# A change to a kernel

A Trainium2 kernel in Tile. Each change is traced through the code before it is run; then its result is given, and at the end why.

## The inputs

From the reference program:

~~~python
D_MODEL = 2048
BATCH = 1
SEQ = 512
DEPTH = 1
EPS = 1e-6
GM_HEADS = 8
GM_HEAD_DIM = 128
GM_W = GM_HEADS * GM_HEAD_DIM
GM_CHUNK = 128
ML_HEADS = 4
ML_QK_DIM = 128
ML_V_DIM = 256
ML_QK_W = ML_HEADS * ML_QK_DIM
ML_W = ML_HEADS * ML_V_DIM
ML_CHUNK = 128
ML_CONV = 4
MIX_W = GM_W + ML_W
SPLITS = [GM_W, GM_W, ML_QK_W, ML_QK_W, ML_W, ML_W, ML_HEADS, ML_HEADS]
PROJ_W = sum(SPLITS)
PEER_HEADS = 8
PEER_QDIM = 128
PEER_HALF = PEER_QDIM // 2
N_KEYS = 128
N_EXPERTS = N_KEYS * N_KEYS
PEER_TOPK = 16
PEER_TOKENS = 128
kernel_name = "hymba_gmlp_mlstm_peer_layer"
_drawn_inputs = setup_inputs
def setup_inputs(seed: int = 0) -> dict:
    key = jax.random.key(seed)
    ks = jax.random.split(key, 24)
    f32 = jnp.float32
    nrm = lambda k, shp, s: jax.random.normal(k, shp, f32) * s
    gain = lambda k, n: 1.0 + 0.02 * jax.random.normal(k, (n,), f32)
    tri = jnp.tril(jnp.ones((GM_CHUNK, GM_CHUNK), f32))
    return {
        "x": jax.random.normal(ks[0], (BATCH, SEQ, D_MODEL), f32),
        "norm1_g": gain(ks[1], D_MODEL),
        "w_in": nrm(ks[2], (D_MODEL, PROJ_W), D_MODEL ** -0.5),
        "gm_vnorm_g": gain(ks[3], GM_W),
        "w_spatial": nrm(ks[4], (GM_HEADS, GM_CHUNK, GM_CHUNK), 0.5 * GM_CHUNK ** -0.5) * tri,
        "b_spatial": 1.0 + 0.01 * jax.random.normal(ks[5], (GM_HEADS, GM_CHUNK), f32),
        "ml_conv_w": nrm(ks[6], (ML_CONV, 2 * ML_QK_W), ML_CONV ** -0.5),
        "ml_conv_b": nrm(ks[7], (2 * ML_QK_W,), 0.01),
        "ml_b_i": nrm(ks[8], (ML_HEADS,), 0.1),
        "ml_b_f": jnp.linspace(3.0, 6.0, ML_HEADS, dtype=f32) + nrm(ks[9], (ML_HEADS,), 0.1),
        "gm_out_g": gain(ks[10], GM_W),
        "ml_out_g": gain(ks[11], ML_W),
        "w_out": nrm(ks[12], (MIX_W, D_MODEL), MIX_W ** -0.5),
        "norm2_g": gain(ks[13], D_MODEL),
        "peer_wq": nrm(ks[14], (D_MODEL, PEER_HEADS * PEER_QDIM), D_MODEL ** -0.5),
        "peer_k1": nrm(ks[15], (PEER_HEADS, N_KEYS, PEER_HALF), PEER_HALF ** -0.5),
        "peer_k2": nrm(ks[16], (PEER_HEADS, N_KEYS, PEER_HALF), PEER_HALF ** -0.5),
        "peer_u": nrm(ks[17], (N_EXPERTS, D_MODEL), D_MODEL ** -0.5),
        "peer_v": nrm(ks[18], (N_EXPERTS, D_MODEL), (PEER_HEADS * PEER_TOPK) ** -0.5),
        "final_g": gain(ks[19], D_MODEL),
    }
def setup_inputs(seed=0):
    import zlib
    import numpy as np
    out = dict(_drawn_inputs(seed))
    spreads = {}
    factors = {'gm_vnorm_g': 64.0,
     'b_spatial': 64.0,
     'ml_conv_b': 8.0,
     'ml_b_i': 64.0,
     'gm_out_g': 19.48,
     'ml_out_g': 18.525,
     'norm2_g': 32.398,
     'final_g': 8.401}
    for name, (base, spread) in spreads.items():
        noise = np.random.default_rng([zlib.crc32(name.encode()), seed]).standard_normal(out[name].shape)
        drawn = base * np.exp(spread * noise) if base else spread * noise
        out[name] = __import__('jax').numpy.asarray(drawn.astype(out[name].dtype))
    for name, factor in factors.items():
        out[name] = (out[name] * factor).astype(out[name].dtype)
    return out
~~~

## The kernel

This version passes the check below.

~~~python
from contextlib import ExitStack
import concourse.bass as bass
import concourse.tile as tile
from concourse import mybir
from concourse._compat import with_exitstack
from concourse.masks import make_identity
F32 = mybir.dt.float32
F32R = mybir.dt.float32r
I32 = mybir.dt.int32
U32 = mybir.dt.uint32
AF = mybir.ActivationFunctionType
ALU = mybir.AluOpType
AX = mybir.AxisListType
PSUM = bass.MemoryType.PSUM
P = 128
T = 512
NT = T // P
D = 2048
KD = D // P
EPS = 1e-6
GH = 8
MH = 4
MV = 256
NP = 8
KP = KD // NP
TOPK = 16
NEG = -3.0e38
BIG = 1.0e30
KSCALE = float(P) ** -0.5
@with_exitstack
def layer(ctx, tc, a, out, dbg=None):
    nc = tc.nc
    dbg = dbg or {}
    def row_bc(src, n):
        return bass.AP(tensor=src.tensor, offset=src.offset, ap=[[0, P], [1, n]])
    def pool(stack, name, bufs=1, side="left"):
        return stack.enter_context(tc.tile_pool(name=name, bufs=bufs, side=side, reuse_waits="tile"))
    keep = pool(ctx, "keep")
    tiny = pool(ctx, "tiny", 4)
    wstack = ExitStack()
    W = {"pool": pool(wstack, "wpool"), "raw": 4, "part": 2}
    ps = ctx.enter_context(tc.tile_pool(name="ps", bufs=4, space=PSUM))
    def bank(tag, name):
        return ps.tile([P, 512], F32, tag=tag, name=name)
    def rstd(dst, ssq, n):
        m = ssq.shape[-1]
        v = tiny.tile([P, 32], F32, tag="rs_v", name="rs_v")[:, :m]
        r = tiny.tile([P, 32], F32, tag="rs_r", name="rs_r")[:, :m]
        t = tiny.tile([P, 32], F32, tag="rs_t", name="rs_t")[:, :m]
        nc.vector.tensor_scalar(v, ssq, 1.0 / n, EPS, op0=ALU.mult, op1=ALU.add)
        nc.scalar.activation(r, v, AF.Sqrt)
        nc.vector.reciprocal(r, r)
        nc.vector.tensor_tensor(t, r, r, op=ALU.mult)
        nc.vector.tensor_tensor(t, t, v, op=ALU.mult)
        nc.vector.tensor_scalar(t, t, -0.5, 1.5, op0=ALU.mult, op1=ALU.add)
        nc.vector.tensor_tensor(dst, r, t, op=ALU.mult)
    def split(src, hi, lo):
        nc.scalar.activation(hi, src, AF.Copy)
        nc.vector.tensor_tensor(lo, src, hi.bitcast(F32), op=ALU.subtract)
    def weight_piece(src, w=KP * 512):
        raw = W["pool"].tile([P, KP * 512], F32, tag="raw", name="raw", bufs=W["raw"])[:, :w]
        hi = W["pool"].tile([P, KP * 512], F32R, tag="whi", name="whi", bufs=W["part"])[:, :w]
        lo = W["pool"].tile([P, KP * 512], F32R, tag="wlo", name="wlo", bufs=W["part"])[:, :w]
        if len(src.shape) == 3:
            j = src.shape[1]
            raw, hi, lo = [z.rearrange("p (j d) -> p j d", j=j) for z in (raw, hi, lo)]
        nc.sync.dma_start(raw, src)
        split(raw, hi, lo)
        return hi, lo
    def mm3(o, sh, sl, mh, ml, start, stop):
        nc.tensor.matmul(o, sh, mh, start=start, stop=False)
        nc.tensor.matmul(o, sh, ml, start=False, stop=False)
        return nc.tensor.matmul(o, sl, mh, start=False, stop=stop)
    ident = keep.tile([P, P], F32, name="ident")
    make_identity(nc, ident)
    zero = keep.tile([P, P], F32, name="zero")
    nc.vector.memset(zero, 0.0)
    tri = keep.tile([P, P], F32, name="tri")
    nc.gpsimd.affine_select(out=tri, in_=zero, pattern=[[1, P]], compare_op=ALU.is_ge,
                            fill=BIG, base=0, channel_multiplier=-1)
    th_stack, xs_stack = ExitStack(), ExitStack()
    tp = pool(th_stack, "tp", side="right")
    Th = tp.tile([P, KD, T], F32R, name="Th")
    Tl = tp.tile([P, KD, T], F32R, name="Tl")
    xp = pool(xs_stack, "xp", side="right")
    with ExitStack() as fx:
        fp = pool(fx, "front", side="right")
        f2 = pool(fx, "front2", 2, side="right")
        g1 = fp.tile([P, KD], F32, name="g1")
        nc.sync.dma_start(g1, a["g1"])
        small = {}
        for n in ("gm_b", "conv_w", "conv_b", "b_if", "g_out", "wsT"):
            small[n] = fp.tile(list(a[n].shape), F32, name=n)
        nc.gpsimd.dma_start(small["b_if"], a["b_if"])
        pg = bank("sm", "pg")
        for j in range(8):
            if j % 4 == 0:
                hi, lo = weight_piece(a["w_gate"][j // 4])
            xr = W["pool"].tile([P, 2, T], F32, tag="raw", name="raw", bufs=W["raw"])
            nc.sync.dma_start(xr, a["xT"][:, 2 * j:2 * j + 2, :])
            for q in range(2):
                k = 2 * j + q
                nc.scalar.activation(Th[:, k, :], xr[:, q, :], AF.Copy, scale=g1[:, k:k + 1])
                nc.vector.scalar_tensor_tensor(Tl[:, k, :], xr[:, q, :], g1[:, k:k + 1], Th[:, k, :].bitcast(F32),
                                               op0=ALU.mult, op1=ALU.subtract)
                c = slice((k % 8) * P, (k % 8 + 1) * P)
                mm3(pg, hi[:, c], lo[:, c], Th[:, k, :], Tl[:, k, :], k == 0, k == KD - 1)
        sq1 = fp.tile([P, NT], F32, name="sq1")
        for t2 in range(2):
            xn = fp.tile([P, 2, D], F32, tag="hm", name="xn")
            for t in range(2):
                nc.sync.dma_start(xn[:, t, :], a["x"][(2 * t2 + t) * P:(2 * t2 + t + 1) * P, :])
                nc.scalar.activation(xn[:, t, :], xn[:, t, :], AF.Square,
                                     accum_out=sq1[:, 2 * t2 + t:2 * t2 + t + 1])
        for n in ("gm_b", "conv_w", "conv_b", "g_out", "wsT"):
            nc.gpsimd.dma_start(small[n], a[n])
        gv = fp.tile([P, 1024], F32, name="gv")
        nc.gpsimd.dma_start(gv, row_bc(a["gm_v"], 1024))
        wsT = small["wsT"]
        nc.gpsimd.affine_select(out=wsT, in_=wsT, pattern=[[0, GH], [1, P]], compare_op=ALU.is_ge,
                                fill=0.0, base=0, channel_multiplier=-1)
        r1 = fp.tile([P, NT], F32, name="r1")
        rstd(r1, sq1, D)
        pr = bank("sm", "pr")
        for t in range(NT):
            nc.tensor.matmul(pr[:, t * P:(t + 1) * P], r1[:, t:t + 1].to_broadcast([P, P]), ident,
                             start=True, stop=True)
        rbc = fp.tile([P, T], F32, name="rbc")
        nc.vector.tensor_copy(rbc, pr)
        b_if = small["b_if"]
        rows = fp.tile([4, 8, T], F32, tag="vg", name="rows")
        ig, xf, e, u, ln, t1, b, msk = [rows[:, n, :] for n in range(8)]
        M = fp.tile([4, T], F32, name="M")
        ai = fp.tile([4, T], F32, name="ai")
        nc.vector.tensor_tensor(ig, pg[0:4, :], rbc[0:4, :], op=ALU.mult)
        nc.vector.tensor_scalar(ig, ig, b_if[:, 0:1], None, op0=ALU.add)
        nc.vector.tensor_tensor(xf, pg[32:36, :], rbc[32:36, :], op=ALU.mult)
        nc.vector.tensor_scalar(xf, xf, b_if[:, 1:2], None, op0=ALU.add)
        nc.scalar.activation(e, xf, AF.Abs)
        nc.scalar.activation(e, e, AF.Exp, scale=-1.0)
        nc.vector.tensor_scalar(u, e, 1.0, None, op0=ALU.add)
        nc.scalar.activation(ln, u, AF.Ln)
        nc.vector.tensor_scalar(t1, u, 1.0, None, op0=ALU.subtract)
        nc.vector.tensor_tensor(t1, e, t1, op=ALU.subtract)
        nc.vector.reciprocal(u, u)
        nc.vector.tensor_tensor(t1, t1, u, op=ALU.mult)
        nc.vector.tensor_tensor(ln, ln, t1, op=ALU.add)
        nc.vector.tensor_scalar(xf, xf, -1.0, 0.0, op0=ALU.mult, op1=ALU.max)
        lf = xf
        nc.vector.tensor_tensor(lf, xf, ln, op=ALU.add)
        nc.vector.tensor_scalar(lf, lf, -1.0, None, op0=ALU.mult)
        nc.vector.memset(msk, 1.0)
        for c in range(NT):
            nc.vector.memset(msk[:, c * P:c * P + 1], 0.0)
        nc.vector.tensor_tensor_scan(b, msk, lf, initial=0.0, op0=ALU.mult, op1=ALU.add)
        aa = ig
        nc.vector.tensor_tensor(aa, ig, b, op=ALU.subtract)
        mp = fp.tile([4, NT + 1], F32, name="mp")
        nc.vector.memset(mp[:, 0:1], 0.0)
        for c in range(NT):
            s = slice(c * P, (c + 1) * P)
            nc.vector.tensor_tensor_scan(M[:, s], aa[:, s], aa[:, s], initial=mp[:, c:c + 1],
                                         op0=ALU.max, op1=ALU.max)
            l = (c + 1) * P - 1
            nc.vector.tensor_tensor(mp[:, c + 1:c + 2], b[:, l:l + 1], M[:, l:l + 1], op=ALU.add)
            nc.scalar.activation(ai[:, s], M[:, s], AF.Exp, scale=-1.0, bias=mp[:, c:c + 1])
        mt = b
        nc.vector.tensor_tensor(mt, b, M, op=ALU.add)
        pc = bank("sm", "pc")
        for c in range(NT):
            for n, src in enumerate((aa, mt)):
                o = (2 * c + n) * 4
                nc.tensor.matmul(pc[:, o:o + 4], src[:, c * P:(c + 1) * P], ident[0:4, 0:4],
                                 start=True, stop=True)
        cols = fp.tile([P, NT, 2, 4], F32, name="cols")
        nc.vector.tensor_copy(cols.rearrange("p a b c -> p (a b c)"), pc[:, 0:32])
        floor = fp.tile([P, NT, 4], F32, name="floor")
        nc.scalar.activation(floor, cols[:, :, 1, :], AF.Exp, scale=-1.0)
        qk = xp.tile([P, 8, T], F32, tag="sA", name="qk")
        for ch in range(2):
            pq = [bank("mm", f"pq{ch}_{i}") for i in range(4)]
            for j in range(NP):
                hi, lo = weight_piece(a["w_in"][ch, j])
                for i in range(4):
                    for q in range(KP):
                        k = KP * j + q
                        c = slice(q * 512 + i * P, q * 512 + (i + 1) * P)
                        mm3(pq[i], hi[:, c], lo[:, c], Th[:, k, :], Tl[:, k, :], k == 0, k == KD - 1)
            for i in range(4):
                ct = 4 * ch + i
                pre = f2.tile([P, 3 + T], F32, tag="pre", name="pre")
                nc.vector.memset(pre[:, 0:3], 0.0)
                nc.vector.tensor_tensor(pre[:, 3:], pq[i], rbc, op=ALU.mult)
                cv = f2.tile([P, T], F32, tag="cv", name="cv")
                w = small["conv_w"]
                nc.vector.tensor_scalar(cv, pre[:, 0:T], w[:, ct, 0:1], None, op0=ALU.mult)
                for j in range(1, 4):
                    nc.vector.scalar_tensor_tensor(cv, pre[:, j:j + T], w[:, ct, j:j + 1], cv,
                                                   op0=ALU.mult, op1=ALU.add)
                nc.scalar.activation(qk[:, ct, :], cv, AF.Silu, bias=small["conv_b"][:, ct:ct + 1])
                if ch == 1:
                    nc.vector.tensor_scalar(qk[:, ct, :], qk[:, ct, :], KSCALE, None, op0=ALU.mult)
        def project(ch, evac):
            pn = [bank("mm", f"pn{ch}_{t}") for t in range(NT)]
            for j in range(NP):
                hi, lo = weight_piece(a["w_in"][ch, j])
                for t in range(NT):
                    for q in range(KP):
                        k = KP * j + q
                        c = slice(q * 512, (q + 1) * 512)
                        s = slice(t * P, (t + 1) * P)
                        mm3(pn[t], Th[:, k, s], Tl[:, k, s], hi[:, c], lo[:, c], k == 0, k == KD - 1)
            for t in range(NT):
                evac(t, pn[t])
        mv = xp.tile([P, NT, MH, MV + 1], F32, tag="sB", name="mv")
        for t in range(NT):
            nc.vector.memset(mv[:, t, :, MV:MV + 1], 1.0)
        for hf in range(2):
            def ev(t, p, hf=hf):
                nc.vector.tensor_scalar(mv[:, t, 2 * hf:2 * hf + 2, 0:MV], p.rearrange("p (h v) -> p h v", h=2),
                                        r1[:, t:t + 1], None, op0=ALU.mult)
            project(2 + hf, ev)
        hm = fp.tile([P, NT, 1024], F32, tag="hm", name="hm")
        Cs = fp.tile([P, MH, MV + 1], F32, name="Cs")
        for c in range(NT):
            s = slice(c * P, (c + 1) * P)
            l = P - 1
            mb = bank("sm", f"mb{c}")
            ab = bank("sm", f"ab{c}")
            for h in range(MH):
                sel = ident[0:4, h:h + 1].to_broadcast([4, P])
                nc.tensor.matmul(mb[:, h * P:(h + 1) * P], sel, M[:, s], start=True, stop=True)
                nc.tensor.matmul(ab[:, h * P:(h + 1) * P], sel, ai[:, s], start=True, stop=True)
            mbv = mb.rearrange("p (h t) -> p h t", h=MH)
            abv = ab.rearrange("p (h t) -> p h t", h=MH)
            E = f2.tile([P, MH, P], F32, tag="E", name="E")
            for h in range(MH):
                nc.vector.scalar_tensor_tensor(E[:, h, :], mbv[:, h, :], cols[:, c, 0, h:h + 1], tri,
                                               op0=ALU.subtract, op1=ALU.max)
            nc.scalar.activation(E, E, AF.Exp, scale=-1.0)
            if c > 0:
                qa = f2.tile([P, MH, P], F32, tag="qa", name="qa")
                nc.vector.tensor_tensor(qa, qk[:, 0:4, s], abv, op=ALU.mult)
                ac = f2.tile([P, MH], F32, tag="ac", name="ac")
                nc.vector.tensor_copy(ac, abv[:, :, l])
            pS = bank("sm", f"pS{c}")
            for h in range(MH):
                nc.tensor.matmul(pS[:, h * P:(h + 1) * P], qk[:, 4 + h, s], qk[:, h, s], start=True, stop=True)
            sT = f2.tile([P, MH, P], F32, tag="sT", name="sT")
            nc.vector.tensor_tensor(sT, pS.rearrange("p (h t) -> p h t", h=MH), E, op=ALU.mult)
            if c < NT - 1:
                pk = bank("sm", f"pk{c}")
                for h in range(MH):
                    nc.tensor.transpose(pk[:, h * P:(h + 1) * P], qk[:, 4 + h, s], ident)
                kw = f2.tile([P, MH, P], F32, tag="kw", name="kw")
                for h in range(MH):
                    nc.vector.tensor_scalar(kw[:, h, :], pk[:, h * P:(h + 1) * P], E[:, h, l:l + 1], None,
                                            op0=ALU.mult)
            for h in range(MH):
                pn = bank("sm", f"pn{c}_{h}")[:, 0:MV + 1]
                nc.tensor.matmul(pn, sT[:, h, :], mv[:, c, h, :], start=True, stop=c == 0)
                if c > 0:
                    nc.tensor.matmul(pn, qa[:, h, :], Cs[:, h, :], start=False, stop=True)
                dn = tiny.tile([P, 2], F32, tag="dn", name="dn")
                nc.vector.tensor_copy(dn[:, 0:1], pn[:, MV:MV + 1])
                nc.vector.scalar_tensor_tensor(dn[:, 1:2], dn[:, 0:1], -1.0, floor[:, c, h:h + 1],
                                               op0=ALU.mult, op1=ALU.max)
                nc.vector.tensor_tensor(dn[:, 0:1], dn[:, 0:1], dn[:, 1:2], op=ALU.max)
                nc.vector.reciprocal(dn[:, 1:2], dn[:, 0:1])
                nc.vector.tensor_scalar(hm[:, c, h * MV:(h + 1) * MV], pn[:, 0:MV], dn[:, 1:2], None, op0=ALU.mult)
                if c < NT - 1:
                    pC = bank("sm", f"pC{c}_{h}")[:, 0:MV + 1]
                    nc.tensor.matmul(pC, kw[:, h, :], mv[:, c, h, :], start=True, stop=True)
                    if c == 0:
                        nc.scalar.activation(Cs[:, h, :], pC, AF.Copy)
                    else:
                        nc.vector.scalar_tensor_tensor(Cs[:, h, :], Cs[:, h, :], ac[:, h:h + 1], pC,
                                                       op0=ALU.mult, op1=ALU.add)
        vg = fp.tile([P, NT, 1024], F32, tag="vg", name="vg")
        sqv = fp.tile([P, NT, 2], F32, name="sqv")
        for hf in range(2):
            def ev(t, p, hf=hf):
                o = vg[:, t, hf * 512:(hf + 1) * 512]
                nc.scalar.activation(o, p, AF.Gelu_apprx_tanh, scale=r1[:, t:t + 1])
                nc.scalar.activation(f2.tile([P, T], F32, tag="cv", name="cv"), o, AF.Square, accum_out=sqv[:, t, hf:hf + 1])
            project(4 + hf, ev)
        sv1 = fp.tile([P, NT], F32, name="sv1")
        nc.vector.tensor_tensor(sv1, sqv[:, :, 0], sqv[:, :, 1], op=ALU.add)
        rv = fp.tile([P, NT], F32, name="rv")
        rstd(rv, sv1, 1024)
        for t in range(NT):
            nc.vector.scalar_tensor_tensor(vg[:, t, :], vg[:, t, :], rv[:, t:t + 1], gv, op0=ALU.mult, op1=ALU.mult)
        for h in range(GH):
            px = bank("sm", f"px{h}")
            d = slice(h * P, (h + 1) * P)
            for t in range(NT):
                nc.tensor.matmul(px[:, t * P:(t + 1) * P], wsT[:, h, :], vg[:, t, d], start=True, stop=True)
            nc.vector.tensor_scalar(vg[:, :, d], px.rearrange("p (t d) -> p t d", t=NT),
                                    small["gm_b"][:, h:h + 1], None, op0=ALU.add)
        def head_norm(y, hf, nh, nm):
            w = 512 // nh
            o = hf * 512
            sq = fp.tile([P, NT, nh], F32, name=f"sq_{nm}{hf}")
            for t in range(NT):
                for h in range(nh):
                    nc.scalar.activation(f2.tile([P, T], F32, tag="cv", name="cv")[:, 0:w],
                                         y[:, t, o + h * w:o + (h + 1) * w], AF.Square, accum_out=sq[:, t, h:h + 1])
            rr = fp.tile([P, NT, nh], F32, name=f"rr_{nm}{hf}")
            rstd(rr.rearrange("p a b -> p (a b)"), sq.rearrange("p a b -> p (a b)"), w)
            for h in range(nh):
                for t in range(NT):
                    v = y[:, t, o + h * w:o + (h + 1) * w]
                    nc.vector.tensor_scalar(v, v, rr[:, t, h:h + 1], None, op0=ALU.mult)
        for hf in range(2):
            def ev(t, p, hf=hf):
                o = vg[:, t, hf * 512:(hf + 1) * 512]
                uu = f2.tile([P, 512], F32, tag="cv", name="cv")
                nc.scalar.activation(uu, p, AF.Gelu_apprx_tanh, scale=r1[:, t:t + 1])
                nc.vector.tensor_tensor(o, o, uu, op=ALU.mult)
            project(6 + hf, ev)
            head_norm(vg, hf, 4, "gm")
        for hf in range(2):
            def ev(t, p, hf=hf):
                o = hm[:, t, hf * 512:(hf + 1) * 512]
                uu = f2.tile([P, 512], F32, tag="cv", name="cv")
                nc.scalar.activation(uu, p, AF.Sigmoid, scale=r1[:, t:t + 1])
                nc.vector.tensor_tensor(o, o, uu, op=ALU.mult)
            project(8 + hf, ev)
            head_norm(hm, hf, 2, "ml")
        for k in range(KD):
            y = (vg, hm)[k // 8]
            d = slice((k % 8) * P, (k % 8 + 1) * P)
            py = bank("sm", f"py{k}")
            for t in range(NT):
                nc.tensor.transpose(py[:, t * P:(t + 1) * P], y[:, t, d], ident)
            go = small["g_out"][:, k:k + 1]
            nc.scalar.activation(Th[:, k, :], py, AF.Copy, scale=go)
            nc.vector.scalar_tensor_tensor(Tl[:, k, :], py, go, Th[:, k, :].bitcast(F32),
                                           op0=ALU.mult, op1=ALU.subtract)
        xa = xp.tile([P, 2, D], F32, tag="sA", name="xa")
        xb = xp.tile([P, 2, D], F32, tag="sB", name="xb")
        xs = [xa[:, 0, :], xa[:, 1, :], xb[:, 0, :], xb[:, 1, :]]
        sq2 = keep.tile([P, NT, 4], F32, name="sq2")
        for t in range(NT):
            nc.gpsimd.dma_start(xs[t], a["x"][t * P:(t + 1) * P, :])
        for ch in range(4):
            po = [bank("mm", f"po{ch}_{t}") for t in range(NT)]
            for j in range(NP):
                hi, lo = weight_piece(a["w_out"][ch, j])
                for t in range(NT):
                    for q in range(KP):
                        k = KP * j + q
                        c = slice(q * 512, (q + 1) * 512)
                        s = slice(t * P, (t + 1) * P)
                        mm3(po[t], Th[:, k, s], Tl[:, k, s], hi[:, c], lo[:, c], k == 0, k == KD - 1)
            for t in range(NT):
                o = xs[t][:, ch * 512:(ch + 1) * 512]
                nc.vector.tensor_tensor(o, po[t], o, op=ALU.add)
                nc.scalar.activation(f2.tile([P, T], F32, tag="cv", name="cv"), o, AF.Square,
                                     accum_out=sq2[:, t, ch:ch + 1])
        if "x2" in dbg:
            for t in range(NT):
                nc.sync.dma_start(dbg["x2"][t * P:(t + 1) * P, :], xs[t])
    eidx = keep.tile([P, P], I32, name="eidx")
    gate0 = keep.tile([P, P], F32, name="gate0")
    x2d = [tc.dram_tile([P, D], F32, name=f"x2d{t}") for t in range(NT)]
    h2d = tc.dram_tile([P, D], F32, name="h2d")
    with ExitStack() as mx:
        mid = pool(mx, "mid", side="right")
        g2c = mid.tile([P, KD], F32, name="g2c")
        nc.gpsimd.dma_start(g2c, a["g2c"])
        ss2 = mid.tile([P, NT], F32, name="ss2")
        r2 = mid.tile([P, NT], F32, name="r2")
        nc.vector.tensor_reduce(ss2, sq2, axis=AX.X, op=ALU.add)
        rstd(r2, ss2, D)
        for t in range(NT):
            dg = mid.tile([P, P], F32, name="dg", bufs=2)
            nc.vector.tensor_scalar(dg, ident, r2[:, t:t + 1], None, op0=ALU.mult)
            for kb in range(4):
                pt = bank("sm", f"pt{t}_{kb}")
                s = slice(t * P, (t + 1) * P)
                for q in range(4):
                    k = 4 * kb + q
                    z = pt[:, q * P:(q + 1) * P]
                    nc.tensor.matmul(z, xs[t][:, k * P:(k + 1) * P], dg, start=True, stop=True)
                    nc.scalar.activation(Th[:, k, s], z, AF.Copy, scale=g2c[:, k:k + 1])
                    nc.vector.scalar_tensor_tensor(Tl[:, k, s], z, g2c[:, k:k + 1], Th[:, k, s].bitcast(F32),
                                                   op0=ALU.mult, op1=ALU.subtract)
        g2 = mid.tile([P, D], F32, name="g2")
        nc.gpsimd.dma_start(g2, row_bc(a["g2"], D))
        hn = mid.tile([P, D], F32, name="hn")
        nc.vector.scalar_tensor_tensor(hn, xs[0], r2[:, 0:1], g2, op0=ALU.mult, op1=ALU.mult)
        nc.gpsimd.dma_start(h2d, hn)
        for t in range(NT):
            nc.gpsimd.dma_start(x2d[t], xs[t])
    xs_stack.close()
    rstack = ExitStack()
    rp = pool(rstack, "route", side="right")
    kk = rp.tile([P, 8, 256], F32, name="kk")
    nc.gpsimd.dma_start(kk, a["kk"])
    io16 = rp.tile([P, 16], F32, name="io16")
    nc.gpsimd.iota(io16, pattern=[[1, 16]], base=0, channel_multiplier=0, allow_small_or_imprecise_dtypes=True)
    qp = rp.tile([P, 8, T], F32, name="qp")
    for ch in range(2):
        pq = [bank("mm", f"pw{ch}_{i}") for i in range(4)]
        for j in range(NP):
            hi, lo = weight_piece(a["wq"][ch, j])
            for i in range(4):
                for q in range(KP):
                    k = KP * j + q
                    c = slice(q * 512 + i * P, q * 512 + (i + 1) * P)
                    mm3(pq[i], hi[:, c], lo[:, c], Th[:, k, :], Tl[:, k, :], k == 0, k == KD - 1)
        for i in range(4):
            nc.scalar.activation(qp[:, 4 * ch + i, :], pq[i], AF.Copy)
    wstack.close()
    W["pool"] = pool(ctx, "wpool2")
    W["raw"], W["part"] = 3, 4
    gstack = ExitStack()
    gp = pool(gstack, "gp")
    h20 = gp.tile([P, D], F32, name="h20")
    nc.gpsimd.dma_start(h20, h2d)
    sels = [gp.tile([P, 3, P], F32, name=f"sels{t}") for t in range(NT)]
    def top16(src, vals, idx):
        nc.vector.max(out=vals[:, 0:8], in_=src)
        nc.vector.max_index(out=idx[:, 0:8], in_max=vals[:, 0:8], in_values=src)
        nc.vector.match_replace(out=src, in_to_replace=vals[:, 0:8], in_values=src, imm_value=NEG)
        nc.vector.max(out=vals[:, 8:16], in_=src)
        nc.vector.max_index(out=idx[:, 8:16], in_max=vals[:, 8:16], in_values=src)
    def route(t):
        s = slice(t * P, (t + 1) * P)
        sc = rp.tile([P, 16, P], F32, name="sc")
        val = rp.tile([P, 16, TOPK], F32, name="val")
        ind = rp.tile([P, 16, TOPK], U32, name="ind")
        sv = rp.tile([P, 8, TOPK], F32, name="sv")
        pos = rp.tile([P, 8, TOPK], U32, name="pos")
        for hb in range(4):
            pz = bank("sm", f"pz{t}_{hb}")
            for q in range(2):
                h = 2 * hb + q
                nc.tensor.matmul(pz[:, q * 256:(q + 1) * 256], qp[:, h, s], kk[:, h, :], start=True, stop=True)
            nc.scalar.activation(sc[:, 4 * hb:4 * hb + 4, :], pz.rearrange("p (l n) -> p l n", l=4), AF.Copy)
            for l in range(4 * hb, 4 * hb + 4):
                top16(sc[:, l, :], val[:, l, :], ind[:, l, :])
                if l % 2:
                    yield
            for h in (2 * hb, 2 * hb + 1):
                cand = rp.tile([P, TOPK, TOPK], F32, name="cand")
                nc.vector.tensor_tensor(cand, val[:, 2 * h, :, None].to_broadcast([P, TOPK, TOPK]),
                                        val[:, 2 * h + 1, None, :].to_broadcast([P, TOPK, TOPK]), op=ALU.add)
                top16(cand.rearrange("p a b -> p (a b)"), sv[:, h, :], pos[:, h, :])
                yield
        inf = rp.tile([P, 16, TOPK], F32, name="inf")
        nc.vector.tensor_copy(inf, ind)
        for n in range(2):
            ru = rp.tile([P, 8, TOPK], U32, name="ru")
            if n == 0:
                nc.vector.tensor_scalar(ru, pos, 4, None, op0=ALU.logical_shift_right)
            else:
                nc.vector.tensor_scalar(ru, pos, 15, None, op0=ALU.bitwise_and)
            rf = rp.tile([P, 8 * TOPK], F32, name="rf")
            nc.vector.tensor_copy(rf, ru.rearrange("p a b -> p (a b)"))
            for h in range(8):
                oh = rp.tile([P, TOPK, TOPK], F32, name="oh")
                r = slice(h * TOPK, (h + 1) * TOPK)
                nc.vector.tensor_tensor(oh, rf[:, r, None].to_broadcast([P, TOPK, TOPK]),
                                        io16[:, None, :].to_broadcast([P, TOPK, TOPK]), op=ALU.is_equal)
                nc.vector.tensor_tensor(oh, oh, inf[:, 2 * h + n, None, :].to_broadcast([P, TOPK, TOPK]),
                                        op=ALU.mult)
                nc.vector.tensor_reduce(sels[t][:, n, r], oh, axis=AX.X, op=ALU.add)
                if h % 2:
                    yield
        g3 = sels[t][:, 2, :].rearrange("p (h k) -> p h k", h=8)
        nc.vector.tensor_tensor(g3, sv, sv[:, :, 0:1].to_broadcast([P, 8, TOPK]), op=ALU.subtract)
        nc.scalar.activation(g3, g3, AF.Exp)
        gs = rp.tile([P, 8], F32, name="gs")
        nc.vector.tensor_reduce(gs, g3, axis=AX.X, op=ALU.add)
        nc.vector.reciprocal(gs, gs)
        nc.vector.tensor_tensor(g3, g3, gs[:, :, None].to_broadcast([P, 8, TOPK]), op=ALU.mult)
        if t == 0:
            ef = rp.tile([P, P], F32, name="ef")
            nc.vector.scalar_tensor_tensor(ef, sels[t][:, 0, :], float(P), sels[t][:, 1, :],
                                           op0=ALU.mult, op1=ALU.add)
            nc.vector.tensor_copy(eidx, ef)
        yield
    NB = (T - P) // 32
    Wd = tc.dram_tile([NB, P, P, 32], F32, name="Wd")
    def combine():
        for t in range(1, NT):
            yield from route(t)
        rstack.close()
        with ExitStack() as wx:
            wp = pool(wx, "wp", side="right")
            io = wp.tile([P, P], F32, name="io")
            nc.gpsimd.iota(io, pattern=[[1, P]], base=0, channel_multiplier=0, allow_small_or_imprecise_dtypes=True)
            for t in range(1, NT):
                pt = bank("sm", f"pst{t}")
                for n in range(3):
                    nc.tensor.transpose(pt[:, n * P:(n + 1) * P], sels[t][:, n, :], ident)
                sT = wp.tile([P, 3, P], F32, name="selT", bufs=2)
                nc.scalar.activation(sT, pt[:, 0:384].rearrange("p (n t) -> p n t", n=3), AF.Copy)
                for blk in range(4):
                    wst = wp.tile([P, P, 32], F32, name="wst", bufs=2)
                    for f in range(8):
                        pw = bank("sm", f"pwb{t}_{blk}_{f}")
                        for i in range(4):
                            c = blk * 32 + f * 4 + i
                            o1 = wp.tile([P, P], F32, name="o1", bufs=4)
                            o2 = wp.tile([P, P], F32, name="o2", bufs=4)
                            nc.vector.tensor_scalar(o1, io, sT[:, 0, c:c + 1], sT[:, 2, c:c + 1],
                                                    op0=ALU.is_equal, op1=ALU.mult)
                            nc.vector.tensor_scalar(o2, io, sT[:, 1, c:c + 1], None, op0=ALU.is_equal)
                            nc.tensor.matmul(pw[:, i * P:(i + 1) * P], o2, o1, start=True, stop=True)
                        nc.scalar.activation(wst[:, :, f * 4:f * 4 + 4].rearrange("p i t -> p t i"),
                                             pw.rearrange("p (t i) -> p t i", t=4), AF.Copy)
                        yield
                    nc.gpsimd.dma_start(Wd[(t - 1) * 4 + blk], wst)
    act = gp.tile([P, P], F32, name="act")
    pace = []
    LAG = 4
    def fetch(src, table, q):
        g = src.tile([P, D], F32, tag="g", name="g", bufs=3)
        i = nc.gpsimd.indirect_dma_start(out=g, out_offset=None, in_=table,
                                         in_offset=bass.IndirectOffsetOnAxis(ap=eidx[:, q:q + 1], axis=0))
        if len(pace) > LAG:
            tc.add_manual_dep(i.ins, pace[-1 - LAG].name, mybir.DependencyInfo(
                mybir.DependencyClass.Sync, mybir.DependencyReason.DATA), reason="pace")
        return g
    def dots():
        for q in range(P):
            g = fetch(gp, a["peer_u"], q)
            nc.vector.tensor_tensor_reduce(out=Th[:, :, 0:P], in0=h20.rearrange("p (k t) -> p k t", k=KD),
                                           in1=g.rearrange("p (k t) -> p k t", k=KD), op0=ALU.mult, op1=ALU.add,
                                           scale=1.0, scalar=0.0, accum_out=act[:, q:q + 1])
            yield
    def advance(g, n):
        for _ in range(n):
            if next(g, 0) == 0:
                return False
        return True
    NE = P
    GE = 8
    NG = NE // GE
    TD = T - P
    Ad = [tc.dram_tile([P, GE, TD], F32, name=f"Ad{g}") for g in range(NG)]
    first, second, comb = route(0), dots(), combine()
    LA = 3
    NPC = 2 * NE
    cpstack = ExitStack()
    C, At, Wt = [], [], []
    def product(g):
        A, c, w = At[g % len(At)], C[g % len(C)], Wt[0]
        nc.sync.dma_start(A, Ad[g])
        yield
        nc.sync.dma_start(w, Wd[:, :, g * GE:(g + 1) * GE, :].rearrange("b p i t -> p b i t"))
        yield
        for j in range(0, GE, 2):
            s = slice(j, j + 2)
            av = A[:, s].rearrange("p j (b t) -> p j b t", t=32)
            nc.vector.tensor_tensor(av, av, w[:, :, s].rearrange("p b j t -> p j b t"), op=ALU.mult)
            split(A[:, s], c[:, 0, s], c[:, 1, s])
            yield
    def v_piece(n):
        g, ch, pc = n // (4 * (GE // 2)), n // (GE // 2) % 4, n % (GE // 2)
        r = (g * GE + 2 * pc) * P
        return weight_piece(a["peer_v"][r:r + 2 * P, ch * 512:(ch + 1) * 512].rearrange("(j p) d -> p j d", p=P))
    queue = [weight_piece(a["u"][n]) for n in range(LA)]
    started = 0
    owed = 0.0
    owed_c = 0.0
    begun = None
    for n in range(NPC):
        e, hf = n // 2, n % 2
        if n + LA < NPC:
            queue.append(weight_piece(a["u"][n + LA]))
        else:
            queue.append(v_piece(n + LA - NPC))
        if n % 4 == 0:
            ast = gp.tile([P, 2, TD], F32, name="ast", bufs=2)
        if hf == 0:
            pu = bank("mm", f"pu{e}")[:, 0:TD]
        hi, lo = queue.pop(0)
        for q in range(8):
            k = 8 * hf + q
            c = slice(q * P, (q + 1) * P)
            last = mm3(pu, hi[:, c], lo[:, c], Th[:, k, P:], Tl[:, k, P:], k == 0, k == KD - 1)
        pace.append(last.ins)
        if hf == 1:
            nc.scalar.activation(ast[:, e % 2, :], pu, AF.Gelu_apprx_tanh)
            if e % 2 == 1:
                o = e % GE - 1
                nc.scalar.dma_start(Ad[e // GE][:, o:o + 2, :], ast)
        if not started:
            if not advance(first, 1):
                started = n + 1
        else:
            owed += P / float(NPC - started)
            while owed >= 1:
                owed -= 1
                advance(second, 1)
            owed_c += 212.0 / (NPC - 16 - started)
            while owed_c >= 1:
                owed_c -= 1
                if not advance(comb, 1) and begun is None:
                    cp = pool(cpstack, "cp", side="right")
                    At.append(cp.tile([P, GE, TD], F32, name="At0"))
                    Wt.append(cp.tile([P, NB, GE, 32], F32, name="Wt0"))
                    C.append(cp.tile([P, 2, GE, TD], F32R, name="C0"))
                    begun = product(0)
            if begun is not None:
                advance(begun, 1)
    assert begun is not None
    advance(second, P)
    advance(begun, GE + 2)
    nc.scalar.activation(gate0, act, AF.Gelu_apprx_tanh)
    nc.vector.tensor_tensor(gate0, gate0, sels[0][:, 2, :], op=ALU.mult)
    gstack.close()
    vp = pool(ctx, "vp")
    At.append(vp.tile([P, GE, TD], F32, name="At1"))
    C.append(tp.tile([P, 2, GE, TD], F32R, tag="Tl", name="C1"))
    acc = tp.tile([P, NT, D], F32, tag="Th", name="acc")
    for t in range(NT):
        nc.gpsimd.dma_start(acc[:, t, :], x2d[t])
    def sums():
        for q in range(P):
            g = fetch(vp, a["peer_v"], q)
            nc.vector.scalar_tensor_tensor(acc[:, 0, :], g, gate0[:, q:q + 1], acc[:, 0, :],
                                           op0=ALU.mult, op1=ALU.add)
            yield
    fg = vp.tile([P, D], F32, name="fg")
    nc.gpsimd.dma_start(fg, row_bc(a["final_g"], D))
    sq3 = vp.tile([P, 3, 4], F32, name="sq3")
    ss3 = vp.tile([P, 4], F32, name="ss3")
    r3 = vp.tile([P, 4], F32, name="r3")
    third = sums()
    nv = NG * 4 * (GE // 2)
    n = 0
    for g in range(NG):
        c = C[g % 2]
        nxt = product(g + 1) if g + 1 < NG else iter(())
        for ch in range(4):
            po = [bank(("mm", "sm")[ch % 2], f"pv{g}_{ch}_{t}") for t in range(3)]
            for pc in range(GE // 2):
                if n + LA < nv:
                    queue.append(v_piece(n + LA))
                hi, lo = queue.pop(0)
                for t in range(3):
                    s = slice(t * P, (t + 1) * P)
                    for j in range(2):
                        e = 2 * pc + j
                        last = mm3(po[t], c[:, 0, e, s], c[:, 1, e, s], hi[:, j], lo[:, j], e == 0, e == GE - 1)
                pace.append(last.ins)
                n += 1
                if n % 15 != 0:
                    owed += P / (nv * 14 / 15.0 - 32)
                    while owed >= 1:
                        owed -= 1
                        advance(third, 1)
                advance(nxt, 1)
            for t in range(3):
                o = acc[:, t + 1, ch * 512:(ch + 1) * 512]
                nc.vector.tensor_tensor(o, po[t], o, op=ALU.add)
                if g == NG - 1:
                    nc.scalar.activation(vp.tile([P, 512], F32, name="sj"), o, AF.Square,
                                         accum_out=sq3[:, t, ch:ch + 1])
                    nc.vector.tensor_tensor(o, o, fg[:, ch * 512:(ch + 1) * 512], op=ALU.mult)
        if g == NG - 2:
            advance(third, P)
            y = vp.tile([P, D], F32, tag="g", name="y", bufs=3)
            nc.scalar.activation(y, acc[:, 0, :], AF.Square, accum_out=ss3[:, 3:4])
            rstd(r3[:, 3:4], ss3[:, 3:4], D)
            nc.vector.scalar_tensor_tensor(y, acc[:, 0, :], r3[:, 3:4], fg, op0=ALU.mult, op1=ALU.mult)
            nc.sync.dma_start(out[0:P, :], y)
    nc.vector.tensor_reduce(ss3[:, 0:3], sq3, axis=AX.X, op=ALU.add)
    rstd(r3[:, 0:3], ss3[:, 0:3], D)
    for t in range(3):
        for hf in range(2):
            s = slice(hf * 1024, (hf + 1) * 1024)
            o = acc[:, t + 1, s]
            if hf:
                nc.scalar.activation(o, o, AF.Copy, scale=r3[:, t:t + 1])
            else:
                nc.vector.tensor_scalar(o, o, r3[:, t:t + 1], None, op0=ALU.mult)
            nc.sync.dma_start(out[(t + 1) * P:(t + 2) * P, s], o)
    cpstack.close()
    th_stack.close()
def prepare(i):
    import numpy as np
    A = {n: np.asarray(v) for n, v in i.items()}
    x = A["x"][0]
    w = A["w_in"]
    def cols(m, lo, hi):
        n = (hi - lo) // 512
        return m[:, lo:hi].reshape(NP, KP, P, n, 512).transpose(3, 0, 2, 1, 4).reshape(n, NP, P, KP * 512)
    wg = np.zeros((D, P), np.float32)
    wg[:, 0:4] = w[:, 5120:5124]
    wg[:, 32:36] = w[:, 5124:5128]
    kk = np.zeros((P, 8, 256), np.float32)
    kk[0:64, :, 0:128] = A["peer_k1"].transpose(2, 0, 1)
    kk[64:128, :, 128:256] = A["peer_k2"].transpose(2, 0, 1)
    o = {
        "xT": x.T.reshape(KD, P, T).transpose(1, 0, 2),
        "x": x,
        "g1": A["norm1_g"].reshape(KD, P).T,
        "w_gate": wg.reshape(2, 8, P, P).transpose(0, 2, 1, 3).reshape(2, P, 1024),
        "w_in": np.concatenate([cols(w, 2048, 4096), cols(w, 1024, 2048), cols(w, 0, 1024), cols(w, 4096, 5120)]),
        "gm_v": A["gm_vnorm_g"],
        "wsT": A["w_spatial"].transpose(2, 0, 1),
        "gm_b": A["b_spatial"].T,
        "conv_w": A["ml_conv_w"].reshape(4, 8, P).transpose(2, 1, 0),
        "conv_b": A["ml_conv_b"].reshape(8, P).T,
        "b_if": np.stack([A["ml_b_i"], A["ml_b_f"]], 1),
        "g_out": np.concatenate([A["gm_out_g"], A["ml_out_g"]]).reshape(KD, P).T,
        "w_out": cols(A["w_out"], 0, D),
        "g2": A["norm2_g"],
        "g2c": A["norm2_g"].reshape(KD, P).T,
        "wq": cols(A["peer_wq"], 0, 1024),
        "kk": kk,
        "u": A["peer_u"].reshape(P, P, 2, 8, P).transpose(0, 2, 4, 3, 1).reshape(2 * P, P, 1024),
        "peer_u": A["peer_u"],
        "peer_v": A["peer_v"],
        "final_g": A["final_g"],
    }
    return {n: np.ascontiguousarray(v) for n, v in o.items()}
def kernel(**inputs):
    import numpy as np
    import concourse.bacc as bacc
    from concourse.bass_utils import run_bass_kernel_spmd as run
    nc = bacc.Bacc("TRN2", target_bir_lowering=False, num_devices=1)
    arrays, args = {}, {}
    for name, v in prepare(inputs).items():
        arrays[f"in_{name}"] = v
        args[name] = nc.dram_tensor(f"in_{name}", v.shape, mybir.dt.from_np(v.dtype), kind="ExternalInput").ap()
    out = nc.dram_tensor("out_0", (T, D), F32, kind="ExternalOutput").ap()
    with tile.TileContext(nc, schedule_with_timeline_sim=True) as tc:
        layer(tc, args, out)
    r = run(nc, [arrays], core_ids=[0])
    return np.asarray(r.results[0]["out_0"]).reshape(1, T, D)
~~~

## The check

Each version is built for the chip and then run in the instruction-level simulator with its race detector on. The run must end, and the outputs must be finite and agree with the reference within bounds. A version can fail by a data race, a semaphore race, a deadlock, NaN or inf, wrong values, a read of memory that it has not written, or a refusal by the build. The simulator fills memory that was never written with NaN and refuses most reads of bytes that still belong to an earlier tile. Tile gives a tile its slot at its first write; tiles of one tag take their slots in the order in which the code first writes them, while other ready work may be reordered; a deadlock over slots is found when the kernel is built.

## Change 1, to the kernel above

~~~diff
--- before.py
+++ after.py
@@ -363,7 +363,7 @@
                 nc.sync.dma_start(dbg["x2"][t * P:(t + 1) * P, :], xs[t])
     eidx = keep.tile([P, P], I32, name="eidx")
     gate0 = keep.tile([P, P], F32, name="gate0")
-    x2d = [tc.dram_tile([P, D], F32, name=f"x2d{t}") for t in range(NT)]
+    x2d = tc.dram_tile([NT, P, D], F32, name="x2d")
     h2d = tc.dram_tile([P, D], F32, name="h2d")
     with ExitStack() as mx:
         mid = pool(mx, "mid", side="right")
@@ -414,7 +414,7 @@
             nc.scalar.activation(qp[:, 4 * ch + i, :], pq[i], AF.Copy)
     wstack.close()
     W["pool"] = pool(ctx, "wpool2")
-    W["raw"], W["part"] = 3, 4
+    W["raw"], W["part"] = 4, 4
     gstack = ExitStack()
     gp = pool(gstack, "gp")
     h20 = gp.tile([P, D], F32, name="h20")
@@ -549,10 +549,12 @@
     C, At, Wt = [], [], []
     def product(g):
         A, c, w = At[g % len(At)], C[g % len(C)], Wt[0]
-        nc.sync.dma_start(A, Ad[g])
-        yield
-        nc.sync.dma_start(w, Wd[:, :, g * GE:(g + 1) * GE, :].rearrange("b p i t -> p b i t"))
-        yield
+        for j in range(0, GE, 4):
+            nc.sync.dma_start(A[:, j:j + 4], Ad[g][:, j:j + 4])
+            yield
+        for b in range(0, NB, 4):
+            nc.sync.dma_start(w[:, b:b + 4], Wd[b:b + 4, :, g * GE:(g + 1) * GE, :].rearrange("b p i t -> p b i t"))
+            yield
         for j in range(0, GE, 2):
             s = slice(j, j + 2)
             av = A[:, s].rearrange("p j (b t) -> p j b t", t=32)
@@ -610,7 +612,7 @@
                 advance(begun, 1)
     assert begun is not None
     advance(second, P)
-    advance(begun, GE + 2)
+    advance(begun, GE + 5)
     nc.scalar.activation(gate0, act, AF.Gelu_apprx_tanh)
     nc.vector.tensor_tensor(gate0, gate0, sels[0][:, 2, :], op=ALU.mult)
     gstack.close()
@@ -618,16 +620,13 @@
     At.append(vp.tile([P, GE, TD], F32, name="At1"))
     C.append(tp.tile([P, 2, GE, TD], F32R, tag="Tl", name="C1"))
     acc = tp.tile([P, NT, D], F32, tag="Th", name="acc")
-    for t in range(NT):
-        nc.gpsimd.dma_start(acc[:, t, :], x2d[t])
     def sums():
+        nc.sync.dma_start(acc[:, 0, :], x2d[0])
         for q in range(P):
             g = fetch(vp, a["peer_v"], q)
             nc.vector.scalar_tensor_tensor(acc[:, 0, :], g, gate0[:, q:q + 1], acc[:, 0, :],
                                            op0=ALU.mult, op1=ALU.add)
             yield
-    fg = vp.tile([P, D], F32, name="fg")
-    nc.gpsimd.dma_start(fg, row_bc(a["final_g"], D))
     sq3 = vp.tile([P, 3, 4], F32, name="sq3")
     ss3 = vp.tile([P, 4], F32, name="ss3")
     r3 = vp.tile([P, 4], F32, name="r3")
@@ -638,49 +637,67 @@
         c = C[g % 2]
         nxt = product(g + 1) if g + 1 < NG else iter(())
         for ch in range(4):
+            if g == 0:
+                nc.sync.dma_start(acc[:, 1:NT, ch * 512:(ch + 1) * 512],
+                                  x2d[1:NT, :, ch * 512:(ch + 1) * 512].rearrange("t p d -> p t d"))
             po = [bank(("mm", "sm")[ch % 2], f"pv{g}_{ch}_{t}") for t in range(3)]
-            for pc in range(GE // 2):
-                if n + LA < nv:
-                    queue.append(v_piece(n + LA))
-                hi, lo = queue.pop(0)
-                for t in range(3):
-                    s = slice(t * P, (t + 1) * P)
-                    for j in range(2):
-                        e = 2 * pc + j
-                        last = mm3(po[t], c[:, 0, e, s], c[:, 1, e, s], hi[:, j], lo[:, j], e == 0, e == GE - 1)
-                pace.append(last.ins)
-                n += 1
-                if n % 15 != 0:
-                    owed += P / (nv * 14 / 15.0 - 32)
-                    while owed >= 1:
-                        owed -= 1
-                        advance(third, 1)
-                advance(nxt, 1)
-            for t in range(3):
+            def part(pc, t, hi, lo):
+                s = slice(t * P, (t + 1) * P)
+                for j in range(2):
+                    e = 2 * pc + j
+                    r = mm3(po[t], c[:, 0, e, s], c[:, 1, e, s], hi[:, j], lo[:, j], e == 0, e == GE - 1)
+                return r
+            def close(t):
                 o = acc[:, t + 1, ch * 512:(ch + 1) * 512]
                 nc.vector.tensor_tensor(o, po[t], o, op=ALU.add)
                 if g == NG - 1:
                     nc.scalar.activation(vp.tile([P, 512], F32, name="sj"), o, AF.Square,
                                          accum_out=sq3[:, t, ch:ch + 1])
                     nc.vector.tensor_tensor(o, o, fg[:, ch * 512:(ch + 1) * 512], op=ALU.mult)
+            if g == NG - 1 and ch == 3:
+                while n + len(queue) < nv:
+                    queue.append(v_piece(n + len(queue)))
+                held = [queue.pop(0) for _ in range(GE // 2)]
+                for t in range(3):
+                    for pc in range(GE // 2):
+                        part(pc, t, *held[pc])
+                    close(t)
+                    nc.vector.tensor_reduce(ss3[:, t:t + 1], sq3[:, t, :], axis=AX.X, op=ALU.add)
+                    rstd(r3[:, t:t + 1], ss3[:, t:t + 1], D)
+                    for hf in range(2):
+                        s = slice(hf * 1024, (hf + 1) * 1024)
+                        o = acc[:, t + 1, s]
+                        if hf:
+                            nc.scalar.activation(o, o, AF.Copy, scale=r3[:, t:t + 1])
+                        else:
+                            nc.vector.tensor_scalar(o, o, r3[:, t:t + 1], None, op0=ALU.mult)
+                        nc.sync.dma_start(out[(t + 1) * P:(t + 2) * P, s], o)
+                continue
+            for pc in range(GE // 2):
+                if n + LA < nv:
+                    queue.append(v_piece(n + LA))
+                hi, lo = queue.pop(0)
+                for t in range(3):
+                    last = part(pc, t, hi, lo)
+                pace.append(last.ins)
+                n += 1
+                if n > 16:
+                    owed += P / (nv - 64.0)
+                    while owed >= 1:
+                        owed -= 1
+                        advance(third, 1)
+                advance(nxt, 1)
+            for t in range(3):
+                close(t)
         if g == NG - 2:
             advance(third, P)
+            fg = vp.tile([P, D], F32, tag="g", name="fg", bufs=3)
+            nc.sync.dma_start(fg, row_bc(a["final_g"], D))
             y = vp.tile([P, D], F32, tag="g", name="y", bufs=3)
             nc.scalar.activation(y, acc[:, 0, :], AF.Square, accum_out=ss3[:, 3:4])
             rstd(r3[:, 3:4], ss3[:, 3:4], D)
             nc.vector.scalar_tensor_tensor(y, acc[:, 0, :], r3[:, 3:4], fg, op0=ALU.mult, op1=ALU.mult)
             nc.sync.dma_start(out[0:P, :], y)
-    nc.vector.tensor_reduce(ss3[:, 0:3], sq3, axis=AX.X, op=ALU.add)
-    rstd(r3[:, 0:3], ss3[:, 0:3], D)
-    for t in range(3):
-        for hf in range(2):
-            s = slice(hf * 1024, (hf + 1) * 1024)
-            o = acc[:, t + 1, s]
-            if hf:
-                nc.scalar.activation(o, o, AF.Copy, scale=r3[:, t:t + 1])
-            else:
-                nc.vector.tensor_scalar(o, o, r3[:, t:t + 1], None, op0=ALU.mult)
-            nc.sync.dma_start(out[(t + 1) * P:(t + 2) * P, s], o)
     cpstack.close()
     th_stack.close()
 def prepare(i):
~~~

### Trace

1. The hunks, in order.
   - `x2d` becomes one DRAM tile `[NT, P, D]` instead of four.
   - `W["raw"]` goes from 3 to 4 in `wpool2`, tag `raw`.
   - `product` loads `A` in two pieces and `w` in three pieces.
   - `advance(begun, GE + 2)` becomes `GE + 5`.
   - The up-front `acc` loads go. Row block 0 is loaded inside `sums`, and blocks 1 to 3 per `ch` at `g == 0`.
   - `fg` leaves its own slot in `vp` and takes a slot of tag `g`.
   - The matmul loop is split into `part` and `close`. The last group runs per `t`, with four pieces in `held`.
   - The pacing of `third` changes, and the output scaling moves into the last group.

2. `x2d`. The writes are `nc.gpsimd.dma_start(x2d[t], xs[t])`, `[P, D]` per `t`. The reads are `x2d[0]` and `x2d[1:NT, :, ch*512:(ch+1)*512].rearrange("t p d -> p t d")`, giving `[P, 3, 512]`. The destination `acc[:, 1:NT, ...]` is `[P, 3, 512]`, with partitions in dim 0. Every read byte has been written, and the kernel orders these through tile tracking. Nothing is missing in the shapes.

3. `W["raw"] = 4`. Does the SBUF still hold everything? Each `raw`, `whi` and `wlo` slot is `KP * 512` = 1024 words, 4096 bytes per partition. `wpool2` becomes 4 × 4096 × 3 = 49152 bytes, against 45056 before. The growth is small but the total is large, so it is added up for each phase in which `wpool2` is open.

4. The left side while `gp` is open, in bytes per partition.
   - `keep`: `ident`, `zero`, `tri`, `eidx` and `gate0` at 512 each, plus `sq2` 64: 2624.
   - `tiny`: three tags × 4 × 128 = 1536, plus `dn` at 4 × 8 = 32 unpadded or 128 padded: 1568 to 1664.
   - `wpool2`: 49152.
   - `gp`: `h20` 8192, four `sels` × 1536 = 6144, `act` 512, `g` 3 × 8192 = 24576, `ast` 2 × 3072 = 6144: 45568.
   - Left sum: 98912 to 99008.

5. The right side. `tp` holds `Th` and `Tl`, 32768 each: 65536. With `rp` open (`kk` 8192, `qp` 16384, `sc` 8192 and smaller tiles, 40544 in all) the whole is about 205088. With `wp` open (`io` 512, `selT` 3072, `wst` 32768, `o1` 2048, `o2` 2048: 40448) it is about 204992. Both are below 208 KiB = 212992.

6. Then `cp` opens. The lines are `cp = pool(cpstack, "cp", side="right")` and the three tiles. `At0` is 8 × 384 × 4 = 12288, `Wt0` is 12 × 8 × 32 × 4 = 12288, and `C0` is 2 × 8 × 384 × 4 = 24576: 49152. This happens inside the `for n in range(NPC)` loop, when `comb` is exhausted. `gstack.close()` comes only after the loop, so all of `gp` is still open. The sum is 99008 + 65536 + 49152 = 213696. Without padding of `dn` it is 213600.

7. Against the limit: the Trainium skill, "SBUF — State Buffer", gives 224 KiB active per partition less 16 KiB of DMA-descriptor scratch, about 208 KiB = 212992. The sum is over by 608 to 704 bytes. Before the change it was 209600, so 3392 bytes were free, and the new `raw` slot needs 4096.

8. Is the limit perhaps looser? The front phase of the passing code can be summed as a cross-check: `keep` and `tiny` 4288, `wpool` 32768, `tp` 65536, `xp` 32832, `front` about 52352, `front2` 24704. That is about 212480, within 512 bytes of 212992. It agrees with 212992 but does not exclude a limit a little above it.

9. Does the removal of `fg` pay for the slot? `fg` (8192) lay in `vp`, opened after `gstack.close()`. Before, `vp` was `At1` 12288, `g` 24576, `fg` 8192, `sj` 2048 and about 112 more: 47216, for a total near 211248. Now that phase is about 207152. The room is won there, and none of it exists while `gp` and `cp` are open together. Could `cp` overlap finished tiles of `gp`? `h20`, `g` and `act` are read until `advance(second, P)`, `sels[0]` until the `gate0` product, and the `raw` slots stay in rotation. Whatever is finished, `gp` is still open there (step 6), so no.

10. `product`. Yields are 2 + 3 + 4 = 9, and `advance(begun, GE + 5)` gives 13. Later groups get 16 calls of `advance(nxt, 1)`, enough for 9. The pieces 0:4 and 4:8 of `A`, and 0:4, 4:8 and 8:12 of `w`, cover both tiles. Each DMA pair has matching shapes: `[P, 4, 384]`, and `[P, 4, 8, 32]` after the rearrange.

11. `acc`. `sums` first runs once `n > 16`, and its own first line loads block 0 before the first accumulate. Blocks 1 to 3 of column group `ch` are loaded at `g == 0` before `close`. Pace: `owed` grows by 128/192 per trip for n = 17 to 240, 224 trips, about 149, so `third` is exhausted by `g == 14`. `advance(third, P)` covers any rest.

12. `fg` in tag `g`. It is allocated at `g == NG - 2`, after the last `fetch`, then `y` takes the next of three slots. `close` reads `fg` only when `g == NG - 1`, so the name is bound. No later `g` tile needs its slot.

13. The last group. At `g == 15, ch == 3`, n = 252 and the queue holds 3, so one piece is added. `held` has 4 pieces, and `whi` and `wlo` have 4 slots each, so no deadlock arises. Each `t` has its own bank, and `e == 0` starts its group. `sq3[:, t, :]` is complete for all four `ch` before the reduce.

14. Weighing. The dataflow changes close. The one fault is the space total in the `gp`-with-`cp` phase, over by about 0.6 to 0.7 KiB, and it would be met at build time before any run. The doubt is the exact limit the builder applies. The forecast is a build refusal for lack of SBUF.

Verdict before the run: the build refuses it (chance of passing: 19 in 100).

### Result

The version was refused by the build.

~~~text
ValueError: Not enough space for pool "cp" with 48 kb per partition, max_allocated=0 in MemoryType.SB. There was 47.15625 kb per partition left
  Pool allocated at kernel.py:37
  line 752, in kernel: layer(tc, args, out)
~~~

## Trying a fix

Steps 6 and 7 found it: `cp` asks for 48 KiB, and 47.15625 remain, 864 bytes short. Keeping `W["raw"]` at 4 requires room elsewhere: `zero` and `tri` hold 1024 bytes of `keep` but serve only the front phase, so they belong in `fp`.

~~~diff
--- before.py
+++ after.py
@@ -74,9 +74,4 @@
     ident = keep.tile([P, P], F32, name="ident")
     make_identity(nc, ident)
-    zero = keep.tile([P, P], F32, name="zero")
-    nc.vector.memset(zero, 0.0)
-    tri = keep.tile([P, P], F32, name="tri")
-    nc.gpsimd.affine_select(out=tri, in_=zero, pattern=[[1, P]], compare_op=ALU.is_ge,
-                            fill=BIG, base=0, channel_multiplier=-1)
     th_stack, xs_stack = ExitStack(), ExitStack()
     tp = pool(th_stack, "tp", side="right")
@@ -87,4 +82,9 @@
         fp = pool(fx, "front", side="right")
         f2 = pool(fx, "front2", 2, side="right")
+        zero = fp.tile([P, P], F32, name="zero")
+        nc.vector.memset(zero, 0.0)
+        tri = fp.tile([P, P], F32, name="tri")
+        nc.gpsimd.affine_select(out=tri, in_=zero, pattern=[[1, P]], compare_op=ALU.is_ge,
+                                fill=BIG, base=0, channel_multiplier=-1)
         g1 = fp.tile([P, KD], F32, name="g1")
         nc.sync.dma_start(g1, a["g1"])
~~~

With 1024 bytes freed, 49312 remain for the 49152 of `cp`: 160 to spare. The front phase is already tight, but its sum stays the same, since `keep` loses what `front` gains. The last reader of `tri` lies in the front phase. The remaining risk is a second fault in the new `acc`, `fg` or `held` code, which the refusal kept from running; its slot order and shapes appear sound. Chance of passing: 85 in 100.

The patched version passed the check.

The run confirms that the build accepts `cp` with the fourth `raw` slot kept, and that the version runs to the end with outputs in bounds; it was not run on a chip. The patch cures the fault for the check and gives up no part of the change. Setting `W["raw"]` back to 3 would also fit by the sums. The 160 spare bytes are arithmetic and leave little room. No run tested the hunks alone.

## Why change 1 failed

The deciding rule, that pools open together must fit one partition, comes from the message. Before the change three `raw` slots left 52384 bytes at this point, 3232 more than `cp` needs; that margin protected the unchanged lines that open `cp` under `gp`. The fourth slot took 4096. The patched version lets the 1024 bytes go when `front` closes, long before `cp` opens.

On a chip. The build refuses this version, so no program exists and nothing reaches a chip.

The trace in hindsight. Steps 4 to 7 decided it. False figures: step 7, "over by 608 to 704 bytes", is 864 by the message, and "3392 bytes were free" is 3232. Step 14 repeats the first as "over by about 0.6 to 0.7 KiB"; it is about 0.84 KiB. With `dn` padded, the listed tiles at 212992 leave 48448 against the reported 48288, so 160 bytes are uncounted or the limit is that much lower; the message does not say which. The refusal settles step 8's doubt: the limit is not loose enough. Step 9 ends the reads of `act` at `advance(second, P)`, but `nc.scalar.activation(gate0, act, AF.Gelu_apprx_tanh)` reads it afterwards; the answer there stands. The pass of the patched version bears out steps 10 to 13 in that no second fault showed.

To carry over. When a change adds a buffer to a pool, sum in bytes every pool open at the tightest moment while that pool is open; space saved in a pool that is not open at that moment does not count there.
